# A change to a kernel

A Trainium2 kernel in Tile. Each change is traced through the code before it is run; then its result is given, and at the end why.

## The inputs

From the reference program:

~~~python
D_MODEL = 1024
BATCH = 1
SEQ = 512
DEPTH = 1
MEM_LEN = 256
EPS = 1e-6
SSD_HEADS = 16
SSD_HEAD_DIM = 64
SSD_WIDTH = SSD_HEADS * SSD_HEAD_DIM
SSD_GROUPS = 4
SSD_STATE = 128
CONV_WIDTH = 4
SSD_CHUNK = 128
CONV_CH = SSD_WIDTH + 2 * SSD_GROUPS * SSD_STATE
DA_HEADS = 8
DA_HEAD_DIM = 64
DA_V_DIM = 2 * DA_HEAD_DIM
DA_WIDTH = DA_HEADS * DA_V_DIM
Q_BLOCK = 128
NUM_BUCKETS = 32
MAX_DISTANCE = 128
IN_SIZES = (SSD_WIDTH, CONV_CH, SSD_HEADS, DA_WIDTH, DA_WIDTH, DA_WIDTH)
IN_WIDTH = SSD_WIDTH + CONV_CH + SSD_HEADS + 3 * DA_WIDTH
MIX_WIDTH = SSD_WIDTH + DA_WIDTH
CROSS_HEADS = 4
CROSS_HEAD_DIM = D_MODEL // CROSS_HEADS
D_FF = 2816
kernel_name = 'hymba_ssd_diffattn_macaron_layer'
~~~

The reference program's inputs, by name, type and shape:

~~~text
x: float32 [1, 512, 1024]
mem: float32 [1, 256, 1024]
norm_ffn1_w: float32 [1, 1024]
ffn1_w_in: float32 [1, 1024, 5632]
ffn1_w_out: float32 [1, 2816, 1024]
norm_mix_w: float32 [1, 1024]
w_in_mix: float32 [1, 1024, 6160]
conv_w: float32 [1, 4, 2048]
conv_b: float32 [1, 2048]
dt_bias: float32 [1, 16]
a_log: float32 [1, 16]
d_skip: float32 [1, 16]
ssd_norm_w: float32 [1, 1024]
lambda_q1: float32 [1, 64]
lambda_k1: float32 [1, 64]
lambda_q2: float32 [1, 64]
lambda_k2: float32 [1, 64]
subln_w: float32 [1, 128]
rel_bias: float32 [32, 8]
w_out_mix: float32 [1, 2048, 1024]
norm_cross_w: float32 [1, 1024]
norm_mem_w: float32 [1, 1024]
w_cq: float32 [1, 1024, 1024]
w_ck: float32 [1, 1024, 1024]
w_cv: float32 [1, 1024, 1024]
w_co: float32 [1, 1024, 1024]
norm_ffn2_w: float32 [1, 1024]
ffn2_w_in: float32 [1, 1024, 5632]
ffn2_w_out: float32 [1, 2816, 1024]
norm_final_w: float32 [1024]
~~~

## The kernel

This version passes the check below. Parts that the changes do not touch are left out, as marked.

~~~python
from contextlib import ExitStack, contextmanager
from itertools import chain, islice
import math
import numpy as np
import concourse.bass as bass
import concourse.tile as tile
from concourse import mybir
from concourse.masks import make_identity, make_upper_triangular
F32 = mybir.dt.float32
R32 = mybir.dt.float32r
AF = mybir.ActivationFunctionType
ALU = mybir.AluOpType
AX = mybir.AxisListType
P = 128
T = 512
D = 1024
KT = D // P
NF = 22
MEM = 256
EPS = 1e-6
NPLAIN = 6
THIRDS = ((0, 8), (8, 8), (16, 6))
THIRDS2 = ((0, 6), (6, 8), (14, 8))
NUM_BUCKETS = 32
MAX_DISTANCE = 128
RW = 640
NSLOT = 55
NHALF = 16
LEAD = 4
W = {"h0": 3.4, "hs": 3.3, "hv": 2.08, "hp": 6.75}
W |= {"g0": 8.28, "gc": 0.75, "gx": 0.92, "gb": 2.59, "gs": 0.51, "gt": 2.0, "gd": 6.9, "gy": 0.38, "gq": 11.02, "gn": 6.52}
W |= {"c0": 4.97, "cs": 3.0, "ct": 4.82}
SPLIT, AHEAD = 5, 2
MASKED = 8e30
B11, B12, B21, B22 = range(4)
LAMBDA_INIT = 0.8 - 0.6 * math.exp(-0.3 * 0)
C_FFN1, C_MIX, C_CROSS, C_MEM, C_FFN2, C_SSD = (8 * i for i in range(6))
C_CONVB = 48
C_CONVW = 64
C_SUBLN = 128
C_DSKIP = 129
NPAR = 137
class Order:
    def __init__(self):
        self.t = 0.0
        self.dense = []
        self.chains = []
    def add(self, gen):
        self.dense.append(gen)
    def spawn(self, gen, after=0.0):
        self.chains.append([self.t + after, gen])
    def step(self, c):
        try:
            c[0] = self.t + next(c[1])
        except StopIteration:
            self.chains.remove(c)
# ... lines 57 to 74 left out
def body(tc, a, dbg=None):
# ... lines 76 to 78 left out
    cp = ctx.enter_context(tc.tile_pool(name="cp", bufs=1))
    wp = ctx.enter_context(tc.tile_pool(name="wp", bufs=3))
    sp = ctx.enter_context(tc.tile_pool(name="sp", bufs=NSLOT))
    tiny = ctx.enter_context(tc.tile_pool(name="tiny", bufs=6))
    acc_p = ctx.enter_context(tc.tile_pool(name="accp", bufs=4, space=bass.MemoryType.PSUM))
    aux_p = ctx.enter_context(tc.tile_pool(name="auxp", bufs=4, space=bass.MemoryType.PSUM))
    dram = ctx.enter_context(tc.tile_pool(name="dram", bufs=1, space=bass.MemoryType.DRAM))
    uid = [0]
    def nm(s):
        uid[0] += 1
        return f"{s}_{uid[0]}"
    def s2(s, dt=F32, shape=(P, T)):
        if math.prod(shape[1:]) <= T // 2:
            return sp.tile(list(shape), dt, tag="s1", name=nm(s), bufs=NHALF)
        return sp.tile(list(shape), dt, tag="s2", name=nm(s))
    def s4(s):
        return sp.tile([P, 4, T // 2], F32, tag=s, name=nm(s), bufs=1)
    def small(s, n, bufs=None):
        return tiny.tile([P, n], F32, tag=s, name=nm(s), bufs=bufs)
    def acc(s, shape=(P, T)):
        return acc_p.tile(list(shape), F32, tag="acc", name=nm(s))
    def aux(s, shape=(P, T)):
        return aux_p.tile(list(shape), F32, tag="aux", name=nm(s))
    def dump(name, t):
        if dbg and name in dbg:
            nc.sync.dma_start(dbg[name], t.bitcast(F32) if t.dtype == R32 else t)
    last, start, last_sum, recent, newest, newest_mm = [], [], [], [], [], []
    V, S, G = nc.vector, nc.scalar, nc.gpsimd
    od = Order()
    def mm(out, w, x, start, stop):
        od.t += (1 if w.dtype == R32 else 4) * (x.free_size() + 8) / 2400
        newest_mm[:] = [nc.tensor.matmul(out, w, x, start=start, stop=stop).ins]
    def transpose(out, x):
        od.t += 2 * (P + 8) / 2400
        nc.tensor.transpose(out, x, ident)
    def split_into(hi, lo, src, scale=None):
        if scale is None:
            return (
                S.activation(hi, src, AF.Copy),
                V.tensor_tensor(lo, src, hi.bitcast(F32), ALU.subtract),
            )
        return (
            S.activation(hi, src, AF.Copy, scale=scale),
            V.scalar_tensor_tensor(lo, src, scale, hi.bitcast(F32), ALU.mult, ALU.subtract),
        )
    def split(s, src, scale=None, half=False, n=T):
        if half:
            both = s2(s, R32, (P, 2, T // 2))
            hi, lo = both[:, 0], both[:, 1]
        else:
            hi, lo = s2(s + "h", R32, (P, n)), s2(s + "l", R32, (P, n))
        last[:] = [i.ins for i in split_into(hi, lo, src, scale)]
        return hi, lo
    def load_w(src, n=D):
        raw = wp.tile([P, n], F32, tag="wr", name=nm("wr"), bufs=6)
        nc.sync.dma_start(raw, src)
        hi = wp.tile([P, n], R32, tag="wh", name=nm("wh"))
        lo = wp.tile([P, n], R32, tag="wl", name=nm("wl"))
        with ExitStack() as after:
            for i in start:
                after.enter_context(tc.issue_after(i))
            recent[:] = [i.ins for i in split_into(hi, lo, raw)]
        return hi, lo
    @contextmanager
    def behind(ins):
        with ExitStack() as after:
            for i in ins:
                after.enter_context(tc.issue_after(i))
            yield
    H = T // 2
    S1, S2, S3, S4 = "S1", "S2", "S3", "S4"
    def halves(t):
        return t.rearrange("p (f t) -> p f t", f=2)
    def hl(pair, sl):
        return pair[0][:, sl], pair[1][:, sl]
    def sums_of(b11, b21, b22, b12, pair=None):
        return next(r for r in sums_in_steps(b11, b21, b22, b12, pair) if r)
# ... lines 156 to 169 left out
    def block_sums(k0, gain, blocks):
        fe, fo = s2("fe"), s2("fo")
        V.tensor_scalar(fe, x[k0], par[:, gain + k0 : gain + k0 + 1], None, ALU.mult)
        V.tensor_scalar(fo, x[k0 + 1], par[:, gain + k0 + 1 : gain + k0 + 2], None, ALU.mult)
        return blocks | sums_of(fe[:, :H], fe[:, H:], fo[:, H:], fo[:, :H])
    def of_halves(even, odd):
        lo, hi = slice(0, H), slice(H, T)
        return {"11": hl(even, lo), "12": hl(odd, lo), "22": hl(odd, hi)}
    def add_product(ps, w, xs, which, first, ks=None):
        wh, wl = w
        n = len(xs)
        for f in range(2):
            out = ps[:, f * H : (f + 1) * H]
            for kp in ks or range(n):
                wc = slice((f * n + kp) * P, (f * n + kp + 1) * P)
                xh, xl = xs[kp][which]
                for j, (a_, b_) in enumerate(((wh, xh), (wh, xl), (wl, xh))):
                    od.t += (H + 32) / 2400
                    newest_mm[:] = [nc.tensor.matmul(out, a_[:, wc], b_, start=first and f == 0 and kp == 0 and j == 0, stop=kp == n - 1 and j == 2, skip_group_check=True).ins]
                yield
    def raw_w(src, *more):
        raw = wp.tile([P, D], F32, tag="wr", name=nm("wr"), bufs=6)
        nc.sync.dma_start(raw, src)
        for m in more:
            last_sum[:] = [G.dma_start(raw, m, accum_op=ALU.add).ins]
        return raw
    def split_w(raw):
        hi = wp.tile([P, D], R32, tag="wh", name=nm("wh"))
        lo = wp.tile([P, D], R32, tag="wl", name=nm("wl"))
        newest[:] = [split_into(hi, lo, raw)[0].ins]
        return hi, lo
    def quad(xs, src, ready, fresh=False):
# ... lines 202 to 214 left out
        if fresh:
            n = len(xs)
            yield from add_product(a_ps, w1, xs, "11", True, range(n - 1))
            yield from add_product(e_ps, w5, xs, S1, True, range(n - 1))
            yield from add_product(a_ps, w1, xs, "11", False, range(n - 1, n))
            with behind(second):
                S.activation(b_ps, a_ps, AF.Copy)
            yield from add_product(e_ps, w5, xs, S1, False, range(n - 1, n))
        else:
            yield from add_product(a_ps, w1, xs, "11", True)
            with behind(second):
                S.activation(b_ps, a_ps, AF.Copy)
            yield from add_product(e_ps, w5, xs, S1, True)
        p5 = s2("p5")
        S.activation(p5, e_ps, AF.Copy)
# ... lines 230 to 246 left out
        yield (a_ps, b_ps), (e_ps, c22)
    def mm3(ps, w, x, first, last, wc=slice(None), xc=slice(None)):
        (wh, wl), (xh, xl) = w, x
        mm(ps, wh[:, wc], xh[:, xc], first, False)
        mm(ps, wh[:, wc], xl[:, xc], False, False)
        mm(ps, wl[:, wc], xh[:, xc], False, last)
    def proj(ps, w, xs, ks=None):
        n = len(xs)
        for k in ks or range(n):
            mm3(ps, w, xs[k], k == 0, k == n - 1, wc=slice(k * P, (k + 1) * P))
            yield
    par = cp.tile([P, NPAR], F32, name="par")
    nc.sync.dma_start(par, a["par"])
    x, wa = [], []
    for k in range(KT):
        xk = cp.tile([P, T], F32, name=f"x{k}")
        nc.sync.dma_start(xk, a["xT"][k])
        x.append(xk)
        w = s2("wa")
        nc.sync.dma_start(w, a["f1a"][k])
        wa.append(w)
    ident = cp.tile([P, P], F32, name="ident")
    make_identity(nc, ident)
    ones = cp.tile([P, P], F32, name="ones")
    V.memset(ones, 1.0)
    ones_r = cp.tile([P, P], R32, name="ones_r")
    S.activation(ones_r, ones, AF.Copy)
    for _ in range(7):
        nc.tensor.matmul(acc("init"), ones_r, ones_r[:, None, :].to_broadcast([P, 4, P]), start=True, stop=True)
    mhalf = cp.tile([P, 4], F32, name="mhalf")
    V.memset(mhalf, -0.5)
    euler = cp.tile([P, 1], F32, name="euler")
    V.memset(euler, math.e)
    tri = cp.tile([P, P], F32, name="tri")
    make_upper_triangular(nc, tri, val=1.0)
    triq = cp.tile([P, P], F32, name="triq")
    make_upper_triangular(nc, triq, val=0.25)
    def inv_rms_cols(ps, nb, scale, eps):
        v = small("nv", nb)
        V.tensor_scalar(v, ps, scale, eps, ALU.mult, ALU.add)
        col = small("ncol", nb, bufs=6)
        G.tensor_tensor(col, v, mhalf[:, :nb], ALU.pow)
        return col
    def row_of(col, nb, first, second):
        ch = tiny.tile([P, nb], R32, tag="ch", name=nm("ch"))
        V.tensor_copy(ch, col)
        cl = small("cl", nb)
        V.tensor_tensor(cl, col, ch.bitcast(F32), ALU.subtract)
        pr = aux("nrow", (P, nb * P))
        for j, (eng, c) in enumerate(((first, ch.bitcast(F32)), (second, cl))):
            diag = s2("ndiag", R32, (P, nb, P))
            eng.tensor_tensor(diag, ident[:, None, :].to_broadcast([P, nb, P]), c[:, :, None].to_broadcast([P, nb, P]), ALU.mult)
            with behind(list(newest_mm)):
                mm(pr, ones_r, diag.rearrange("p a b -> p (a b)"), j == 0, j == 1)
        return pr
    class Stat:
        def __init__(self, n_tok=T):
            self.n = n_tok
            self.acc = None
            self.row = None
        def add(self, xk):
            if self.acc is None:
                self.acc = s2("nacc", shape=(P, self.n))
                S.activation(self.acc, xk, AF.Square)
            else:
                sq = s2("nsq", shape=(P, self.n))
                S.activation(sq, xk, AF.Square)
                V.tensor_tensor(self.acc, self.acc, sq, ALU.add)
        def finish(self, apart=2.5):
            nb = self.n // P
            ps = aux("nps", (P, nb))
            for b in range(nb):
                mm(ps[:, b : b + 1], self.acc[:, b * P : (b + 1) * P], ones[:, 0:1], True, True)
            self.col = inv_rms_cols(ps, nb, 1.0 / D, EPS)
            yield apart
            pr = row_of(self.col, nb, V, V)
            self.row = s2("row", shape=(P, nb * P))
            S.activation(self.row, pr, AF.Copy)
    def make_h(k, c):
        return split("hm", x[k], par[:, c + k : c + k + 1])
    def normed(st, c, dst):
        yield from st.finish()
        hf = {}
        for k in range(KT + 1):
            if k < KT:
                hf[k] = s2("hf")
                V.scalar_tensor_tensor(hf[k], x[k], par[:, c + k : c + k + 1], st.row, ALU.mult, ALU.mult)
            if k > 0:
                dst.append(split("hn", hf.pop(k - 1)))
                yield 1.6
    def gated(pg, pu, row):
        gate = s2("gate")
        V.tensor_tensor(gate, pg, row, ALU.mult)
        S.activation(gate, gate, AF.Silu)
        V.tensor_tensor(gate, pu, gate, ALU.mult)
        return gate
    def ffn_quads(xs, wq, st, nq, made, places, sums=None, fresh=False):
        for q in range(nq):
# ... lines 345 to 347 left out
            gs, us = out
            gate, th = s4("gate"), s4("th")
            for i in range(2):
                row = st.row[:, None, i * H : (i + 1) * H].to_broadcast([P, 2, H])
                V.tensor_tensor(gate[:, 2 * i : 2 * i + 2], halves(gs[i]), row, ALU.mult)
            S.activation(gate, gate, AF.Silu)
            for i in range(2):
                V.tensor_tensor(th[:, places[i]], halves(us[i]), gate[:, 2 * i : 2 * i + 2], ALU.mult)
            made(th)
            yield
    def whole_tiles(g):
        def made(th):
            for f in range(2):
                g.append(split("g", th[:, 2 * f : 2 * f + 2].rearrange("p a b -> p (a b)")))
        return made
    BY_TILE = slice(0, None, 2), slice(1, None, 2)
    BY_BLOCK = slice(0, None, 3), slice(1, 3)
    def block_tiles(g, n):
        def steps(th, blocks, apart):
            b11 = [s2("g11" + p_, R32, (P, H)) for p_ in "hl"]
            split_into(*b11, th[:, 0])
            blocks["11"] = tuple(b11)
            yield apart
            for sums in sums_in_steps(*(th[:, i] for i in range(4)), pair=(th[:, 0:2], th[:, 1:3])):
                blocks |= sums or {}
                yield apart
            raw = split("g", th[:, 2:4].rearrange("p a b -> p (a b)"))
            lo, hi = slice(0, H), slice(H, T)
            blocks |= {"22": hl(raw, lo), "12": hl(raw, hi)}
        def made(th):
            g.append({})
            if len(g) < n:
                od.spawn(steps(th, g[-1], 2.9), 2.9)
            else:
                for _ in steps(th, g[-1], 0.0):
                    pass
        return made
    def ffn_first(h, wa):
        ps = [acc("pa"), aux("pa"), acc("pa"), aux("pa")]
        for k in range(KT):
            for n in range(4):
                mm3(ps[n], wa[k], h[k], k == 0, k == KT - 1, wc=slice(n * P, (n + 1) * P))
            yield
        yield ps[0], ps[2]
        yield ps[1], ps[3]
    def ffn1(h, wa, on_final, at_out):
        row4, xs = None, []
        wq, plain = iter(a["f1q"]), a["f1i"]
        for ti, (_, nf) in enumerate(THIRDS):
            g = []
            nq = nf // 2
            if ti == 0:
                for made in ffn_first(h, wa):
                    if made is None:
                        yield
                    else:
                        g.append(split("g", gated(*made, st1.row)))
                row4 = s2("row4")
                V.tensor_scalar(row4, st1.row, 0.5, None, ALU.mult)
                for n in range(NPLAIN - 2):
# ... lines 408 to 410 left out
                    yield from proj(pu, load_w(plain[n][1]), h)
                    g.append(split("g", gated(pg, pu, st1.row)))
                nq -= NPLAIN // 2
            yield from ffn_quads(xs, wq, st1, nq, whole_tiles(g), BY_TILE)
# ... lines 415 to 425 left out
    for k in range(KT):
        h1.append(make_h(k, C_FFN1))
        wa_s.append(split("wa", wa[k]))
    start.extend(last)
    with tc.issue_after(start[0]):
# ... lines 431 to 433 left out
    def beside(ti):
        if ti == 1:
            od.spawn(prepare())
            od.spawn(memory_norm())
        elif ti == 2:
            od.spawn(memory_prep(hm))
    def fin1(o):
        st_mix.add(x[o])
        if o == KT - 1:
            od.spawn(normed(st_mix, C_MIX, h), 3.0)
            od.spawn(block_sums_in_dram(), 10.0)
    od.spawn(st1.finish(), 18.0)
    od.add(ffn1(h1, wa_s, fin1, beside))
    nlam = cp.tile([P, 1], F32, name="nlam")
    wsub = cp.tile([P, 1], F32, name="wsub")
    dskh = cp.tile([P, 8], F32, name="dskh")
    rel_d = dram.tile([8, RW], F32, name="rel_d")
    rel_z = dram.tile([8, P, RW + 1], F32, name="rel_z")
    def prepare():
        lamv = cp.tile([P, 4, 64], F32, name="lamv")
        yield 0.0
        nc.sync.dma_start(lamv, a["lam"].partition_broadcast(P))
        lamp = small("lamp", 64, bufs=2)
        lsum = small("lsum", 2, bufs=1)
# ... lines 458 to 463 left out
        V.tensor_scalar(nlam, nlam, -LAMBDA_INIT, None, ALU.add)
        V.tensor_scalar(wsub, par[:, C_SUBLN : C_SUBLN + 1], 1.0 - LAMBDA_INIT, None, ALU.mult)
        V.tensor_scalar(dskh, par[:, C_DSKIP : C_DSKIP + 8], 0.5, None, ALU.mult)
        rel_sb = s2("rel_sb", shape=(NUM_BUCKETS, 8))
        nc.sync.dma_start(rel_sb, a["rel_bias"])
        hot = [s2("hot", shape=(NUM_BUCKETS, H)) for _ in range(2)]
        for i in range(2):
            nc.sync.dma_start(hot[i], a["hot"][:, i * H : (i + 1) * H])
        rel_far = s2("rel_far", shape=(8, RW - T))
        V.memset(rel_far, MASKED)
        nc.gpsimd.dma_start(rel_d[:, T:], rel_far)
        yield 7.5
        prel = aux("prel", (8, T))
        for i in range(2):
            mm(prel[:, i * H : (i + 1) * H], rel_sb, hot[i], True, True)
        for i in range(2):
            S.activation(hot[i][:8], prel[:, i * H : (i + 1) * H], AF.Copy, scale=-8.0)
            nc.gpsimd.dma_start(rel_d[:, i * H : (i + 1) * H], hot[i][:8])
        nc.gpsimd.dma_start(rel_z[:, :, :RW], rel_d[:, None, :].to_broadcast([8, P, RW]))
    def bc_c(t):
        return t[:, None, :].to_broadcast([P, 4, 16])
    def flat(t):
        return t.rearrange("p a b -> p (a b)")
    def col64(s):
        return cp.tile([P, 4, 16], F32, name=s)
    cum, cdec, dend, dth = col64("cum"), col64("cdec"), col64("dend"), col64("dth")
    cum_d = dram.tile([64, P], F32, name="cum_d")
    def steps_dense():
        wdt = s2("wdt", shape=(P, KT, 16))
        nc.sync.dma_start(wdt, a["wdt"])
        wdts = s2("wdts", R32, (P, KT, 2, 16))
        S.activation(wdts[:, :, 0, :], wdt, AF.Copy)
        V.tensor_tensor(wdts[:, :, 1, :], wdt, wdts[:, :, 0, :].bitcast(F32), ALU.subtract)
        pdt = acc("pdt", (32, T))
        for k in range(KT):
            for j in range(2):
                mm(pdt, wdts[:, k].rearrange("p a b -> p (a b)"), h[k][j], k == 0 and j == 0, k == KT - 1 and j == 1)
            yield
        od.spawn(steps(pdt), 0.0)
    def steps(pdt):
        dtf = s2("dtf", shape=(32, T))
        S.activation(dtf, pdt, AF.Copy)
        ii = s2("ii", shape=(32, 16))
        nc.gpsimd.dma_start(ii, a["ii"])
        hb = s2("hb", shape=(P, 2, 16))
        nc.gpsimd.dma_start(hb, a["hb"].partition_broadcast(P))
        yield 4.5
        pdk = aux("pdk", (P, 4, 16))
        for c in range(4):
            mm(pdk[:, c, :], dtf[:, c * P : (c + 1) * P], ii, True, True)
        dtr, dta, dtz, dte, dtp, la = (s2("dt", shape=(P, 4, 16)) for _ in range(6))
        V.tensor_tensor(dtr, pdk, bc_c(hb[:, 0]), ALU.add)
        S.activation(dta, dtr, AF.Abs)
        S.activation(dte, dta, AF.Exp, scale=-1.0)
        V.tensor_scalar(dtz, dte, 2.0, None, ALU.add)
        V.reciprocal(dtz, dtz)
        V.tensor_tensor(dtz, dtz, dte, ALU.mult)
        V.tensor_tensor(dte, dtz, dtz, ALU.mult)
        V.tensor_scalar(dtp, dte, 1.0 / 19, None, ALU.mult)
        for n in range(17, 2, -2):
            V.scalar_tensor_tensor(dtp, dtp, 1.0 / n, dte, ALU.add, ALU.mult)
        V.scalar_tensor_tensor(dtp, dtp, 1.0, dtz, ALU.add, ALU.mult)
        V.tensor_scalar(dtr, dtr, 0.0, None, ALU.max)
        V.scalar_tensor_tensor(dtr, dtp, 2.0, dtr, ALU.mult, ALU.add)
        dump("dt", dtr)
        ea = small("ea", 16, bufs=1)
        G.tensor_tensor(ea, euler[:, 0:1].to_broadcast([P, 16]), hb[:, 1], ALU.pow)
        V.scalar_tensor_tensor(la, dtr, -1.0, bc_c(ea), ALU.mult, ALU.mult)
        V.tensor_scalar(dth, dtr, 0.5, None, ALU.mult)
        yield 7.5
        pcum = aux("pcum", (P, 2, 64))
        mm(pcum[:, 0], tri, flat(la), True, True)
        mm(pcum[:, 1], ones, flat(la), True, True)
        V.tensor_copy(flat(cum), pcum[:, 0])
        V.tensor_tensor(flat(dend), pcum[:, 1], flat(cum), ALU.subtract)
        S.activation(flat(cdec), pcum[:, 1], AF.Exp)
        S.activation(dend, dend, AF.Exp)
        V.tensor_scalar(dend, dend, 0.5, None, ALU.mult)
        yield 1.5
        pct = aux("pct", (64, P))
        transpose(pct, flat(cum))
        ct_sb = s2("ct_sb", shape=(64, P))
        V.tensor_copy(ct_sb, pct)
        nc.gpsimd.dma_start(cum_d, ct_sb)
        for j in range(2):
            decays(0, j)
        dump("cum", cum)
    ya = [None] * 8
    vs = {}
    def values(hg):
        pv = [acc("pv") for _ in range(4)]
        for kk in range(4):
            w = load_w(a["wv"][hg, kk])
            if kk < 3:
                order = [(k2, tb) for k2 in range(2) for tb in range(4)]
            else:
                order = [(k2, tb) for tb in range(4) for k2 in range(2)]
            for k2, tb in order:
                k = 2 * kk + k2
                mm3(pv[tb], h[k], w, k == 0, k == KT - 1, wc=slice(tb * P, (tb + 1) * P), xc=slice(k2 * T, (k2 + 1) * T))
                yield
        vs[hg] = [split("v", pv[tb]) for tb in range(4)]
    biases = {}
    def ask_bias(hd):
        biases[hd] = s2("bias")
        S.dma_start(biases[hd], bass.AP(rel_z.tensor, rel_z.offset + hd * P * (RW + 1) + P - 1, [[RW, P], [1, T]]))
    def queries_keys(hd):
        if hd == 0:
            ask_bias(0)
        if hd < 7:
            ask_bias(hd + 1)
        pq = acc("pq")
        yield from proj(pq, load_w(a["wq"][hd]), h)
        q = split("q", pq, -1.0)
        pk = acc("pk")
        yield from proj(pk, load_w(a["wk"][hd]), h)
        kq = split("k", pk)
        od.spawn(head(hd, q, kq, biases.pop(hd)), W["h0"])
    def head(hd, q, kq, bias):
        es, w0, w1 = {}, {}, {}
        sm = [small("sm", 4) for _ in range(2)]
        def scores(i):
            n = P * (i + 1)
            ps = [aux("ps") for _ in range(2)]
            for j, (u, w) in enumerate(((0, 0), (0, 1), (1, 0))):
                for c in range(2):
                    pc = slice(64 * c, 64 * c + 64)
                    mm(ps[c][:, :n], q[u][pc, i * P : (i + 1) * P], kq[w][pc, :n], j == 0, j == 2)
            es[i] = []
# ... lines 593 to 598 left out
        def combine(i):
            n = P * (i + 1)
            e = es[i]
            rc = small("rc", 1)
            V.reciprocal(rc, sm[1][:, i : i + 1])
            rl = small("rl", 1)
            V.scalar_tensor_tensor(rl, sm[0][:, i : i + 1], nlam, rc, ALU.mult, ALU.mult)
            V.scalar_tensor_tensor(e[0][:, :n], e[1][:, :n], rl, e[0][:, :n], ALU.mult, ALU.add)
            e.pop()
        def turn(j):
            n = P * (4 - j)
            pt = aux("pt")
            for i in range(j, 4):
                transpose(pt[:, (i - j) * P : (i - j + 1) * P], es[i][0][:, j * P : (j + 1) * P])
            if n <= T // 2:
                both = s2("wt", R32, (P, 2, n))
                w0[j], w1[j] = both[:, 0], both[:, 1]
            else:
                w0[j], w1[j] = s2("wt", R32, (P, n)), s2("wt", R32, (P, n))
            split_into(w0[j], w1[j], pt[:, :n])
        for s in range(6):
# ... lines 620 to 625 left out
            yield W["hs"]
        es.clear()
        while hd // 4 not in vs:
            yield 1.0
        v = vs[hd // 4]
        hs = slice((hd % 4) * P, (hd % 4 + 1) * P)
        po = aux("po")
        for j in range(4):
            mm3(po[:, j * P :], v[j], (w0[j], w1[j]), j == 0, j == 3, wc=hs)
        w0.clear()
        w1.clear()
        of = s2("of")
        S.activation(of, po, AF.Copy)
# ... lines 639 to 648 left out
        V.scalar_tensor_tensor(ev, ss, 1.0 / P, ev, ALU.mult, ALU.add)
        rr = small("rr", 4)
        G.tensor_tensor(rr, ev, mhalf, ALU.pow)
        on = s2("on", shape=(P, 4, P))
        V.tensor_tensor(on, pt.rearrange("p (a b) -> p a b", b=P), rr[:, :, None].to_broadcast([P, 4, P]), ALU.mult)
        yield W["hp"]
        pt = aux("pot")
        for b in range(4):
            transpose(pt[:, b * P : (b + 1) * P], on[:, b])
        ya[hd] = split("ya", pt, wsub)
        dump(f"ya_{hd}", ya[hd][0])
    wcv = []
    def out_attn(hg, o0, o1, prep=False):
        ws = {o: load_w(a["woa"][hg, o], 4 * P) for o in range(o0, o1) if prep}
        yield lambda: all(y is not None for y in ya[4 * hg : 4 * hg + 4])
        heads = ya[4 * hg : 4 * hg + 4]
        for o in range(o0, o1):
            po = acc("pm")
            yield from proj(po, ws.get(o) or load_w(a["woa"][hg, o], 4 * P), heads)
            V.tensor_tensor(x[o], x[o], po, ALU.add)
            if prep and len(wcv) < 2:
                wcv.append(load_w(a["wcv"][len(wcv)]))
        if o1 == KT:
            ya[4 * hg : 4 * hg + 4] = [None] * 4
    def silu2(src):
        th = s2("th2")
        S.activation(th, src, AF.Tanh, scale=0.5)
        V.scalar_tensor_tensor(th, th, 1.0, src, ALU.add, ALU.mult)
        return th
    def xbc_tile(n, dst):
        ps = acc("pxbc")
        yield from proj(ps, load_w(a["wxbc"][n]), h)
        y = s2("conv")
        cw = C_CONVW + 4 * n
        S.activation(y, ps, AF.Identity, bias=par[:, C_CONVB + n : C_CONVB + n + 1], scale=par[:, cw + 3 : cw + 4])
        for j in (2, 1, 0):
            d = 3 - j
            V.scalar_tensor_tensor(y[:, d:], ps[:, : T - d], par[:, cw + j : cw + j + 1], y[:, d:], ALU.mult, ALU.add)
        dst.append(silu2(y))
    ys = [None] * 8
    def group_dense(g):
        bc, xs, zs = [], [], []
        if g == 3:
            od.spawn(memory_prep(hm2, 3.0), 1.0)
        yield from xbc_tile(8 + g, bc)
        yield from xbc_tile(12 + g, bc)
        for j in range(2):
            yield from xbc_tile(2 * g + j, xs)
        od.spawn(group(g, bc[0], bc[1], xs, zs), W["g0"])
        for j in range(2):
            ps = acc("pz")
            yield from proj(ps, load_w(a["wz"][2 * g + j]), h)
            zs.append(silu2(ps))
    rows_of = {}
    def decays(g, j):
        rows_of[g, j], both = [], s4(("gate", "th")[j])
        for hh in range(2):
            r = both[:, 2 * hh : 2 * hh + 2].rearrange("p a (b c) -> p (a b) c", c=P)
            hd = 4 * g + 2 * j + hh
            S.dma_start(r, bass.AP(cum_d.tensor, cum_d.offset + hd * P, [[0, P], [16 * P, 4], [1, P]]))
            rows_of[g, j].append(r)
    def group(g, bt, ct, xs, zs):
        hsl = slice(4 * g, 4 * g + 4)
        def by_head(t):
            return t.rearrange("p c (h e) -> p c h e", e=64)
        pcb = aux("pcb", (P, 4, P))
        for c in range(4):
            mm(pcb[:, c], bt[:, c * P : (c + 1) * P], ct[:, c * P : (c + 1) * P], True, True)
        cbm = s2("cbm", shape=(P, 4, P))
        V.tensor_tensor(cbm, pcb, triq[:, None, :].to_broadcast([P, 4, P]), ALU.mult)
        yield W["gc"]
        xdt, xde = [], []
        for c2 in range(2):
            pt = aux("pxt", (P, 2, 256))
            for c in range(2):
                for j in range(2):
                    transpose(pt[:, c, j * P : (j + 1) * P], xs[j][:, (2 * c2 + c) * P : (2 * c2 + c + 1) * P])
            xd = s2("xdt", shape=(P, 2, 256))
            V.tensor_tensor(by_head(xd), by_head(pt), dth[:, 2 * c2 : 2 * c2 + 2, hsl, None].to_broadcast([P, 2, 4, 64]), ALU.mult)
            nc2 = 2 - c2
            xe = s2("xde", shape=(P, nc2, 256))
            V.tensor_tensor(by_head(xe), by_head(xd[:, :nc2]), dend[:, 2 * c2 : 2 * c2 + nc2, hsl, None].to_broadcast([P, nc2, 4, 64]), ALU.mult)
            xdt.append(xd)
            xde.append(xe)
            yield W["gx"]
        pb = aux("pbt", (P, 3, P))
        for c in range(3):
            transpose(pb[:, c], bt[:, c * P : (c + 1) * P])
        btk = s2("btk", shape=(P, 3, P))
        S.activation(btk, pb, AF.Copy)
        yield W["gb"]
        st = []
        for c in range(3):
            pst = aux("pst", (P, 256))
            mm(pst, btk[:, c], xde[c // 2][:, c % 2], True, True)
            sc = s2("st", shape=(P, 256))
            if c == 0:
                S.activation(sc, pst, AF.Copy)
            else:
                V.tensor_tensor(
                    sc.rearrange("p (h e) -> p h e", e=64),
                    st[-1].rearrange("p (h e) -> p h e", e=64),
                    cdec[:, c, hsl, None].to_broadcast([P, 4, 64]),
# ... lines 752 to 758 left out
        for j in range(2):
            rs = rows_of.pop((g, j))
            py = aux("py")
            e2 = s2("e2")
            for hh in range(2):
                hd = 4 * g + 2 * j + hh
                pp = slice(64 * hh, 64 * hh + 64)
                r = rs[hh]
                S.activation(e2[pp], r[pp].rearrange("p a b -> p (a b)"), AF.Exp)
                for c in range(4):
                    S.activation(r[:, c], r[:, c], AF.Relu, bias=cum[:, c, hd : hd + 1], scale=-1.0)
                S.activation(r, r, AF.Exp, scale=-1.0)
                V.tensor_tensor(r, r, cbm, ALU.mult)
            yield W["gd"] + (W["gt"] if j == 0 else 0.0)
            pf = aux("pf")
            with behind(list(newest_mm)):
                for c in range(1, 4):
                    mm(pf[:, c * P : (c + 1) * P], st[c - 1][:, j * P : (j + 1) * P], ct[:, c * P : (c + 1) * P], True, True)
                for c in range(4):
                    for hh in range(2):
                        pp = slice(64 * hh, 64 * hh + 64)
                        mm(py[pp, c * P : (c + 1) * P], xdt[c // 2][:, c % 2, (2 * j + hh) * 64 : (2 * j + hh + 1) * 64], rs[hh][:, c], True, True)
            if g < 3:
                decays(g + 1, j)
            dsk = dskh[:, 2 * g + j : 2 * g + j + 1]
            V.scalar_tensor_tensor(e2[:, P:], pf[:, P:], 0.5, e2[:, P:], ALU.mult, ALU.mult)
            y = s2("y")
            V.scalar_tensor_tensor(y, xs[j], dsk, py, ALU.mult, ALU.add)
            V.tensor_tensor(y[:, P:], y[:, P:], e2[:, P:], ALU.add)
            dump(f"y_{2*g+j}", y)
            yz.append(y)
            yield W["gy"]
        while len(zs) < 2:
            yield 1.0
        sq = []
        for j in range(2):
            V.tensor_tensor(yz[j], yz[j], zs[j], ALU.mult)
            q_ = s2("ysq")
            S.activation(q_, yz[j], AF.Square)
            sq.append(q_)
        G.tensor_tensor(sq[0], sq[0], sq[1], ALU.add)
        yield W["gq"]
        pn = aux("pn", (P, 4))
        for b in range(4):
            mm(pn[:, b : b + 1], sq[0][:, b * P : (b + 1) * P], ones[:, 0:1], True, True)
        rr = inv_rms_cols(pn, 4, 1.0 / (4 * 256), EPS)
        rh = small("rh", 4)
        V.tensor_scalar(rh, rr, 0.5, None, ALU.mult)
        yield W["gn"]
        pr = row_of(rh, 4, G, G)
        for j in range(2):
            n = 2 * g + j
            V.scalar_tensor_tensor(yz[j], yz[j], par[:, C_SSD + n : C_SSD + n + 1], pr, ALU.mult, ALU.mult)
            ys[n] = split("ys", yz[j])
            dump(f"ys_{n}", ys[n][0])
    st_mem = Stat(MEM)
    ck, cv = [], []
    def memory_tile(k):
        mk = s2("mem", shape=(P, MEM))
        nc.sync.dma_start(mk, a["memT"][k])
        return mk
    def memory_norm():
        mem = [memory_tile(k) for k in range(KT)]
        for mk in mem:
            yield 1.25
            with behind(recent):
                st_mem.add(mk)
        yield 3.0
        yield from st_mem.finish(42.0)
    def memory_prep(dst, apart=2.0):
        mem = [memory_tile(k) for k in range(KT)]
        for k, mk in enumerate(mem):
            with behind(recent):
                dst.append(split("hm", mk, par[:, C_MEM + k : C_MEM + k + 1], True))
            yield apart
    def memory_keys():
        pairs = []
        for n in range(0, KT, 2):
            ps = (aux, acc)[n // 4]("pck", (P, 2, MEM))
            for j in range(2):
                yield from proj(ps[:, j], load_w(a["wck"][n + j]), hm)
            pairs.append(ps)
        hm.clear()
        od.spawn(keys_apart(pairs), 1.0)
        yield lambda: len(h) == KT
    def keys_apart(pairs):
        for ps in pairs:
            kf = s2("ckf", shape=(P, 2, MEM))
            V.tensor_tensor(kf, ps, st_mem.row[:, None, :].to_broadcast([P, 2, MEM]), ALU.mult)
            hi, lo = (s2("ck", R32, (P, 2, MEM)) for _ in range(2))
            split_into(hi, lo, kf)
            ck.extend((hi[:, j], lo[:, j]) for j in range(2))
            yield 2.5
    def memory_values():
        pv = [[acc("pcv") for _ in range(2)] for _ in range(2)]
        def part(k, w, tb, n):
            mm3(pv[tb][n], hm2[k], w, k == 0, k == KT - 1, wc=slice(tb * P, (tb + 1) * P), xc=slice(n * T, (n + 1) * T))
        banks = [(tb, n) for tb in range(2) for n in range(2)]
        for k in range(KT - 2):
            w = wcv[k] if k < len(wcv) else load_w(a["wcv"][k])
            for tb, n in banks:
                part(k, w, tb, n)
                yield
        ws = [load_w(a["wcv"][k]) for k in range(KT - 2, KT)]
        for tb, n in banks:
            for j in range(2):
                part(KT - 2 + j, ws[j], tb, n)
                yield
            if n == 0:
                cv.append([])
            cv[tb].append(split("cv", pv[tb][n], st_mem.col[:, tb : tb + 1]))
        hm2.clear()
    def out_proj(src, wts, ready, update, ahead=AHEAD):
        ps = [acc("pm") for _ in range(ahead)]
        ws = [load_w(wts[o]) for o in range(ahead)]
        yield lambda: all(s is not None for s in src[:6])
        for o in range(ahead):
            yield from proj(ps[o], ws[o], src, range(6))
        yield ready
        for o in range(ahead):
            yield from proj(ps[o], ws[o], src, range(6, 8))
            update(o, ps[o])
        for o in range(ahead, KT):
            po = acc("pm")
            yield from proj(po, load_w(wts[o]), src)
            update(o, po)
    st_c, h_c = Stat(), []
    def upd_c(o, po):
        V.tensor_tensor(x[o], x[o], po, ALU.add)
        h_c.append(make_h(o, C_CROSS))
        st_c.add(x[o])
        dump(f"x2_{o}", x[o])
        if o == KT - 1:
            h.clear()
            od.spawn(islice(st_c.finish(), 1), 3.0)
    hm, hm2 = [], []
    od.add(memory_keys())
    od.add(queries_keys(0))
    od.add(steps_dense())
    od.add(values(0))
    for hd in range(1, 4):
        od.add(queries_keys(hd))
    od.add(group_dense(0))
    od.add(out_attn(0, 0, 8))
    od.add(values(1))
    for hd in range(4, 8):
        od.add(queries_keys(hd))
    od.add(group_dense(1))
    od.add(out_attn(1, 0, SPLIT))
    od.add(group_dense(2))
    od.add(group_dense(3))
    od.add(out_attn(1, SPLIT, 8, True))
    od.add(memory_values())
    od.add(out_proj(ys, a["wos"], lambda: all(y is not None for y in ys), upd_c))
    oc = [None] * 8
    def cross_dense(hd):
        ps = [acc("pcq") for _ in range(2)]
        for j in range(2):
            yield from proj(ps[j], load_w(a["wcq"][2 * hd + j]), h_c)
        q = [split("cq", ps[j], 0.0625) for j in range(2)]
        od.spawn(cross(hd, q), W["c0"])
    def cross(hd, q):
        pth = [None, None]
        es = [None, None]
        for s in range(3):
            if s < 2:
                ps = aux("pcs", (P, 2, MEM))
                for i in range(2):
                    for j in range(2):
                        qs = slice((2 * s + i) * P, (2 * s + i + 1) * P)
                        mm3(ps[:, i], q[j], ck[2 * hd + j], j == 0, j == 1, wc=qs)
                mx = small("cmx", 2)
                V.tensor_reduce(mx, ps, axis=AX.X, op=ALU.max, negate=True)
                col = st_c.col[:, 2 * s : 2 * s + 2]
                V.tensor_tensor(mx, mx, col, ALU.mult)
                sm = small("csm", 2)
                e = es[s] = s2("ce", shape=(P, 2, MEM))
                for i in range(2):
# ... lines 937 to 942 left out
            if s > 0:
                e = es[s - 1]
                pt = aux("cpt", (P, 2, 2 * P))
                for kb in range(2):
                    for i in range(2):
                        transpose(pt[:, kb, i * P : (i + 1) * P], e[:, i, kb * P : (kb + 1) * P])
                pth[s - 1] = split("pth", pt.rearrange("p a b -> p (a b)"))
                yield W["ct"]
        for j in range(2):
            po = aux("pco")
            f = 2 * hd + j
            for i2 in range(2):
                for kb in range(2):
                    mm3(po[:, i2 * 256 : i2 * 256 + 256], cv[kb][f // 4], pth[i2], kb == 0, kb == 1, wc=slice((f % 4) * P, (f % 4 + 1) * P), xc=slice(kb * 256, kb * 256 + 256))
            oc[f] = split("oc", po)
    st_2, xs_2, half = Stat(), [], {}
    def upd_2(o, po):
        V.tensor_tensor(x[o], x[o], po, ALU.add)
        gain = par[:, C_FFN2 + o : C_FFN2 + o + 1]
        if o % 2:
            h, l = split("hm", x[o], gain)
            half["12"], half["22"] = hl((h, l), slice(0, H)), hl((h, l), slice(H, T))
            xs_2.append(block_sums(o - 1, C_FFN2, dict(half)))
        else:
# ... lines 967 to 970 left out
        if o == 4:
            od.spawn((0.5 for _ in turn(0)), 1.0)
        if o == KT - 1:
            od.spawn(st_2.finish(8.0), 5.0)
    for hd in range(4):
        od.add(cross_dense(hd))
    od.add(out_proj(oc, a["wco"], lambda: all(y is not None for y in oc), upd_2))
    def turn(n):
        pt = [aux("pxf") for _ in range(4)]
        for j in range(4):
            for tb in range(4):
                transpose(pt[tb][:, j * P : (j + 1) * P], x[4 * n + j][:, tb * P : (tb + 1) * P])
        for tb in range(4):
            S.activation(x[4 * n + tb], pt[tb], AF.Copy)
            yield
    isum = [[dram.tile([P, D], F32, name=f"isum{g}{t}") for t in range(2)] for g in range(NF // 2)]
    wsum = [[dram.tile([P, nf // 2 * T], F32, name=f"wsum{c}{t}") for t in range(4)] for c, (_, nf) in enumerate(THIRDS2)]
    def block_sums_in_dram():
        jobs = []
        for c, (f0, nf) in enumerate(THIRDS2):
            gs = range(f0 // 2, (f0 + nf) // 2)
            jobs += [(isum[g][0], a["f2q"][g][0], a["f2q"][g][1]) for g in gs]
            jobs += [(isum[g][1], a["f2q"][g][2], isum[g][0]) for g in gs]
            blocks, sums = a[f"f2b{c}"], wsum[c]
            for t, (to, more) in enumerate(((blocks[B12], blocks[B11]), (blocks[B12], blocks[B22]), (blocks[B22], sums[0]), (blocks[B21], sums[2]))):
                for k in range(0, nf // 2 * T, D):
                    ks = slice(k, min(k + D, nf // 2 * T))
                    jobs.append((sums[t][:, ks], to[:, ks], more[:, ks]))
        for n in range(len(jobs) + LEAD):
            if n < len(jobs):
                nc.sync.dma_start(jobs[n][0], jobs[n][1])
                yield 5.0
            if n >= LEAD:
# ... lines 1004 to 1006 left out
    def out_blocks(c, g, col4, ncol4, last):
# ... lines 1008 to 1010 left out
        def fetch(of, part):
            raw = wp.tile([P, (part[1] - part[0]) * T], F32, tag="wr", name=nm("wr"), bufs=6)
            nc.sync.dma_start(raw, of[:, part[0] * T : part[1] * T])
            return raw
        def weights(of, part, raw=None):
            raw = raw or fetch(of, part)
            w = raw.shape[1]
            hi = wp.tile([P, w], R32, tag="wh", name=nm("wh"))
            lo = wp.tile([P, w], R32, tag="wl", name=nm("wl"))
            split_into(hi, lo, raw)
            return hi, lo
        def some(ps, w, which, part, t, first):
            ts = slice(t * P, (t + 1) * P)
            for k in range(*part):
                (wh, wl), (gh, gl) = w, g[k][which]
                ws = slice((k - part[0]) * T, (k - part[0] + 1) * T)
                for j, (a_, b_) in enumerate(((gh, wh), (gl, wh), (gh, wl))):
                    od.t += (T + 8) / 2400
                    newest_mm[:] = [nc.tensor.matmul(ps, a_[:, ts], b_[:, ws], start=first and k == 0 and j == 0, stop=k == n - 1 and j == 2, skip_group_check=True).ins]
                yield
        def product(ps, of, which, first=False):
            for part in parts:
                w = weights(of, part)
                for t in range(2):
                    yield from some(ps[t], w, which, part, t, first)
        def update(tb, half_, src, sign=1, done=True):
            col = (col4 if sign > 0 else ncol4)[:, tb : tb + 1]
            V.scalar_tensor_tensor(x[4 * half_ + tb], src, col, x[4 * half_ + tb], ALU.mult, ALU.add)
            if last is not None and done:
                last[0](tb, half_)
# ... lines 1041 to 1044 left out
        if c == 0:
            nc.tensor.matmul(b_ps[1], ones_r, ones_r[:, None, :].to_broadcast([P, 4, P]), start=True, stop=True)
        sums = wsum[c]
        both = [product(a_ps, blocks[B11], "11", True), product(e_ps, sums[0], S1, True)]
        for _ in parts:
            for m in both:
                for _ in range(2 * 2):
                    if next(m, 1) is None:
                        yield
        for m in both:
            yield from m
        u2 = []
# ... lines 1057 to 1081 left out
    def at_last(parts, blocks, sums, e_ps, b_ps, fetch, weights, some, update, store):
        first, second = parts
        s4, t4 = ([fetch(of, part) for part in parts] for of in (blocks[B22], sums[3]))
        ws = [weights(None, part, raw) for part, raw in zip(parts, s4)]
        wt = [weights(None, first, t4[0])]
        for w, part in zip(ws, parts):
# ... lines 1088 to 1100 left out
    def ffn2():
# ... lines 1102 to 1118 left out
        def store(tb):
            rr = root[tb]
            S.activation(x[tb], x[tb], AF.Copy, scale=rr)
            V.tensor_scalar(x[4 + tb], x[4 + tb], rr, None, ALU.mult)
            nc.sync.dma_start(a["out"][tb][:, T:], x[4 + tb])
            (nc.sync if tb < 3 else S).dma_start(a["out"][tb][:, :T], x[tb])
        for c, (_, nf) in enumerate(THIRDS2):
            g = []
            yield from ffn_quads(xs_2, wq, st_2, nf // 2, block_tiles(g, nf // 2), BY_BLOCK, in_sums, c == 0)
# ... lines 1128 to 1142 left out
def rel_buckets():
    n = np.arange(T - 1, -1, -1)
    max_exact = NUM_BUCKETS // 2
    nf = np.maximum(n, 1).astype(np.float32)
    large = max_exact + (
        np.log(nf / np.float32(max_exact)) / np.float32(math.log(MAX_DISTANCE / max_exact)) * np.float32(NUM_BUCKETS - max_exact)
    ).astype(np.int32)
    bucket = np.where(n < max_exact, n, np.minimum(large, NUM_BUCKETS - 1))
    return (np.arange(NUM_BUCKETS)[:, None] == bucket[None, :]).astype(np.float32)
def layout(i):
    def tiles(w):
        k, n = w.shape
        return np.ascontiguousarray(w.reshape(k // P, P, n // P, P).transpose(2, 1, 0, 3).reshape(n // P, P, k))
    def cols(v):
        return v.reshape(-1, P).T
    d = {}
    d["xT"] = np.ascontiguousarray(i["x"][0].T).reshape(KT, P, T)
    d["memT"] = np.ascontiguousarray(i["mem"][0].T).reshape(KT, P, MEM)
    for n, s in (("1", "ffn1"), ("2", "ffn2")):
        wi = tiles(i[f"{s}_w_in"][0]).reshape(2 * NF, P, KT // 2, 2, P)
# ... lines 1163 to 1170 left out
        wo = i[f"{s}_w_out"][0]
        for t, (f0, nf) in enumerate(THIRDS if n == "1" else THIRDS2):
            part = wo[f0 * P : (f0 + nf) * P]
            if n == "1":
# ... lines 1175 to 1189 left out
    for n in ("q", "k", "o"):
        d[f"wc{n}"] = tiles(i[f"w_c{n}"][0])
    d["wcv"] = np.ascontiguousarray(i["w_cv"][0].reshape(KT, P, D))
    par = [cols(i[n].reshape(-1)) for n in ("norm_ffn1_w", "norm_mix_w", "norm_cross_w", "norm_mem_w", "norm_ffn2_w", "ssd_norm_w", "conv_b")]
    par.append(i["conv_w"][0].reshape(4, 16, P).transpose(2, 1, 0).reshape(P, 64))
    par.append(cols(i["subln_w"].reshape(-1)))
    par.append(np.repeat(i["d_skip"][0].reshape(8, 2), 64, axis=1).T)
    w1 = i["ffn1_w_in"][0].reshape(KT, P, 2, NF * P)
    d["f1a"] = np.ascontiguousarray(w1[:, :, :, : 2 * P]).reshape(KT, P, 4 * P)
    d["par"] = np.ascontiguousarray(np.concatenate(par, axis=1))
    d["final"] = np.ascontiguousarray(i["norm_final_w"].reshape(2, T))
    d["lam"] = np.stack([i[n][0] for n in ("lambda_q1", "lambda_k1", "lambda_q2", "lambda_k2")])
# ... lines 1202 to 1206 left out
def kernel(**inputs):
# ... lines 1208 to 1211 left out
    for name, v in layout({k: np.asarray(v) for k, v in inputs.items()}).items():
        arrays[f"in_{name}"] = v
        aps[name] = nc.dram_tensor(f"in_{name}", v.shape, mybir.dt.from_np(v.dtype), kind="ExternalInput").ap()
    aps["out"] = nc.dram_tensor("out", (4, P, D), F32, kind="ExternalOutput").ap()
# ... lines 1216 to 1220 left out
~~~

## The check

Each version is built for the chip and then run in the instruction-level simulator with its race detector on. The run must end, and the outputs must be finite and agree with the reference within bounds. A version can fail by a data race, a semaphore race, a deadlock, NaN or inf, wrong values, a read of memory that it has not written, or a refusal by the build. The simulator fills memory that was never written with NaN and refuses most reads of bytes that still belong to an earlier tile. Tile gives a tile its slot at its first write; tiles of one tag take their slots in the order in which the code first writes them, while other ready work may be reordered; a deadlock over slots is found when the kernel is built.

## Change 1, to the kernel above

~~~diff
--- before.py
+++ after.py
@@ -540,8 +540,10 @@
         S.activation(dend, dend, AF.Exp)
         V.tensor_scalar(dend, dend, 0.5, None, ALU.mult)
         yield 1.5
+        by_hd = s2("by_hd", shape=(P, 16, 4))
+        V.tensor_copy(by_hd.rearrange("p h c -> p c h"), cum)
         pct = aux("pct", (64, P))
-        transpose(pct, flat(cum))
+        transpose(pct, flat(by_hd))
         ct_sb = s2("ct_sb", shape=(64, P))
         V.tensor_copy(ct_sb, pct)
         nc.gpsimd.dma_start(cum_d, ct_sb)
@@ -688,8 +690,6 @@
     ys = [None] * 8
     def group_dense(g):
         bc, xs, zs = [], [], []
-        if g == 3:
-            od.spawn(memory_prep(hm2, 3.0), 1.0)
         yield from xbc_tile(8 + g, bc)
         yield from xbc_tile(12 + g, bc)
         for j in range(2):
@@ -701,12 +701,9 @@
             zs.append(silu2(ps))
     rows_of = {}
     def decays(g, j):
-        rows_of[g, j], both = [], s4(("gate", "th")[j])
-        for hh in range(2):
-            r = both[:, 2 * hh : 2 * hh + 2].rearrange("p a (b c) -> p (a b) c", c=P)
-            hd = 4 * g + 2 * j + hh
-            S.dma_start(r, bass.AP(cum_d.tensor, cum_d.offset + hd * P, [[0, P], [16 * P, 4], [1, P]]))
-            rows_of[g, j].append(r)
+        both = s4(("gate", "th")[j]).rearrange("p a (b c) -> p (a b) c", c=P)
+        S.dma_start(both, bass.AP(cum_d.tensor, cum_d.offset + (4 * g + 2 * j) * 4 * P, [[0, P], [1, 8 * P]]))
+        rows_of[g, j] = [both[:, 4 * hh : 4 * hh + 4] for hh in range(2)]
     def group(g, bt, ct, xs, zs):
         hsl = slice(4 * g, 4 * g + 4)
         def by_head(t):
@@ -838,7 +835,6 @@
             for j in range(2):
                 yield from proj(ps[:, j], load_w(a["wck"][n + j]), hm)
             pairs.append(ps)
-        hm.clear()
         od.spawn(keys_apart(pairs), 1.0)
         yield lambda: len(h) == KT
     def keys_apart(pairs):
@@ -852,7 +848,7 @@
     def memory_values():
         pv = [[acc("pcv") for _ in range(2)] for _ in range(2)]
         def part(k, w, tb, n):
-            mm3(pv[tb][n], hm2[k], w, k == 0, k == KT - 1, wc=slice(tb * P, (tb + 1) * P), xc=slice(n * T, (n + 1) * T))
+            mm3(pv[tb][n], hm[k], w, k == 0, k == KT - 1, wc=slice(tb * P, (tb + 1) * P), xc=slice(n * T, (n + 1) * T))
         banks = [(tb, n) for tb in range(2) for n in range(2)]
         for k in range(KT - 2):
             w = wcv[k] if k < len(wcv) else load_w(a["wcv"][k])
@@ -867,7 +863,7 @@
             if n == 0:
                 cv.append([])
             cv[tb].append(split("cv", pv[tb][n], st_mem.col[:, tb : tb + 1]))
-        hm2.clear()
+        hm.clear()
     def out_proj(src, wts, ready, update, ahead=AHEAD):
         ps = [acc("pm") for _ in range(ahead)]
         ws = [load_w(wts[o]) for o in range(ahead)]
@@ -891,7 +887,7 @@
         if o == KT - 1:
             h.clear()
             od.spawn(islice(st_c.finish(), 1), 3.0)
-    hm, hm2 = [], []
+    hm = []
     od.add(memory_keys())
     od.add(queries_keys(0))
     od.add(steps_dense())
~~~

### Trace

1. The diff, hunk by hunk.
 - `steps`: new tile `by_hd` `(P, 16, 4)` (tag `s1`), filled by a VectorE copy from `cum`. The transpose into `pct` now reads it, so `ct_sb` and `cum_d` get another row order.
 - `group_dense`: the spawn of `memory_prep(hm2, 3.0)` at `g == 3` goes.
 - `decays`: two DMAs per call become one over the whole `s4` tile (tag `gate` or `th`). `rows_of` holds two slices of it.
 - `memory_keys`: `hm.clear()` goes.
 - `memory_values`: reads `hm[k]`, then clears `hm`. The name `hm2` is removed.

2. Shapes of the copy. `by_hd.rearrange("p h c -> p c h")` is `[P, 4, 16]` with steps 1 and 4, and `cum` is `[P, 4, 16]`. They match element for element, and both are F32 in SBUF. The view starts at partition 0 and its partition step is one row, since only free dimensions are permuted. The copy writes all 64 elements, so the transpose reads no unwritten byte.

3. Row numbering. `flat(by_hd)` puts (h, c) at column 4h + c.
 - The transpose gives `pct` `[64, P]`, with row 4h + c holding the cumulative values of head h, chunk c.
 - `ct_sb` carries it to `cum_d`. The old row was 16c + h.
 - Does any printed reader still use the old order? `decays` is the only printed reader of `cum_d`. `group` reads `cum`, `cdec`, `dend` and `dth` directly, and those keep `[P, 4, 16]`.

4. The new DMA source. Its offset is `(4 * g + 2 * j) * 4 * P`, with 1024 contiguous elements broadcast over partitions.
 - g=0, j=0: rows 0 to 7, which are heads 0 and 1, chunks 0 to 3 each.
 - g=1, j=1: offset 6 * 512 = 3072, rows 24 to 31, heads 6 and 7.
 - g=3, j=1: offset 14 * 512 = 7168, ending at 8192 = 64 * 128, exactly the end of `cum_d`.
 Nothing runs out of bounds.

5. The destination. `s4` gives `[P, 4, 256]`, and the rearrangement with c=128 gives `[P, 8, 128]`, contiguous in each partition.
 - Slice hh takes blocks 4hh to 4hh+3. The old view `both[:, 2*hh:2*hh+2]` covered the same bytes.
 - Block 4hh + c receives head `4*g + 2*j + hh`, chunk c, which is what `r[:, c]` with `cum[:, c, hd : hd + 1]` expects. Values agree.
 - The destination has dims 128, 8, 128 and the source 128, 1024. Does that mismatch matter? Element counts and linear order agree. Nothing printed shows whether the builder insists on equal ranks, and the Trainium skill does not say. This stays a small build risk.

6. Is the one larger DMA ordered? `ct_sb` goes to `cum_d` by the gpsimd queue, then the scalar queue reads `cum_d`. The Trainium skill's DMA page says that two DMAs are ordered only by a wait on the first one's completion semaphore. `cum_d` is a tracked DRAM tile, the hand-built AP names its tensor, and the read follows the write in the code, so the wait is generated. For g+1 the new `gate` or `th` tile takes the slot after the last reader of the old one, the `py` matmuls. `decays(g + 1, j)` comes after those matmuls in the code. The order holds.

7. The `s1` tag. `by_hd` has 64 elements per partition, so it takes one of 16 half slots. Its only reader is the transpose on the next lines, which needs no later `s1` tile. The removed `memory_prep` call no longer takes eight `mem` half tiles near group 3. Pressure falls there.

8. The `hm` list. `memory_prep(hm)` is spawned at `ti == 2` and appends 8 pairs in order. `memory_keys` projects with `hm[0]` to `hm[7]`. With the clear gone, `memory_values` finds the same 8 entries, made from the same `memT` tiles and `C_MEM` gains as the old `hm2`. `part(k, ...)` slices `wc` 0:128 and 128:256 of each 256-wide half, which fits. The last use is `part(7, ...)`, before the new clear. No printed line reads `hm2` any more.

9. Slots of `s2`. Each `hm` entry is `(P, 2, 256)`, 512 elements, hence one full slot and eight in all. They now live from ffn1's end until `memory_values`. Does the live set pass 55?
 - Around head 7: `h` 16, `hm` 8, `vs[1]` 8, `ys` 0 and 1 4, `ya` 4 and 5 4, new q and k 4, bias 1, and head 6 with `es` and `wt` about 8. That is about 53.
 - More than two heads in flight would exceed it. A `queries_keys` takes 2 * 24 * 520/2400 = 10.4 µs, and a head's own matmuls and transposes add about 7. So heads are about 17 µs apart, while one lasts about 32. About two overlap.

10. More points of the same count.
 - `group_dense(1)`: `h` 16, `hm` 8, `vs[1]` 8, `ys` 4, `ya` 6, head 7 8, `bc` and conv tiles 3 or 4: about 54.
 - After head 7 ends: `h` 16, `hm` 8, `ys` 4, `ya` 8, group 1 about 12, next group's tiles 4: about 52.
 - Start of `group_dense(3)`: `h` 16, `hm` 8, `ya` 8, `ys` 8, group 2 about 12, `bc` 2 or 3: about 55.
 The old code reached a similar load a little later in that phase, once `hm2` had filled. The count is at the edge. A small excess can be only a delay, if the older tiles' last readers need no later `s2` tile. It is a deadlock if they do. Parts of `head` and `group` are left out, so no cycle can be established.

11. SBUF space is unchanged, since `NSLOT` and `NHALF` stay as they were and no new `cp` tile appears.

12. Timing of the Python chains. Without the spawned `memory_prep`, `od.chains` is shorter. `memory_values` no longer depends on that chain having finished. With `hm` complete from the start, a partly filled list cannot cause an index failure.

13. Weighing. The layout change is consistent in writer, DMA and readers, and the memory tiles are the same values. The riskiest new access is `memory_values` reading `hm[k]` held across every head. The missing clear closes it as to contents, and the counts of steps 9 and 10, at or just under 55, close it only narrowly as to slots. A slot deadlock at build is the main remaining danger, and the DMA rank mismatch is a lesser one. The forecast is a pass, with modest confidence.

Verdict before the run: it passes the check (chance of passing: 56 in 100).

### Result

The version deadlocked.

~~~text
DeadlockException: Deadlock detected!
Tile gate_1040_5469 (needed by I-5470, InstDMACopy from kernel.py::705) is waiting for a slot of tag 'gate' of pool 'sp' (bufs=1); all of that tag's slots are held by gate_736_4258.
Tile th_1057_5561 (needed by I-5562, InstDMACopy from kernel.py::705) is waiting for a slot of tag 'th' of pool 'sp' (bufs=1); all of that tag's slots are held by th_737_4260.
Tile ql_852_4705 (needed by I-4707, InstTensorScalarPtr from kernel.py::122) is waiting for a slot of tag 's2' of pool 'sp' (bufs=55); all of that tag's slots are held by bias_752_4336, bias_776_4451, bias_815_4590, ck_645_3916, ck_646_3917, ck_648_3934, ck_649_3935, ck_657_3964, ck_658_3965, ck_660_3982, ck_661_3983, ec_834_4652, ec_845_4691, hm_525_3319, hm_526_3334, hm_533_3361, hm_540_3389, hm_541_3404, hm_548_3432, hm_555_3460, hm_556_3475, hnh_599_3680, hnh_602_3698, hnh_608_3725, hnh_611_3747, hnh_618_3775, hnh_624_3802, hnh_627_3824, hnh_633_3850, hnl_600_3681, hnl_603_3699, hnl_609_37 [cut]
Tile pxbc_957_5075 (needed by I-5082, InstMatmult from kernel.py::110) is waiting for a slot of tag 'acc' of pool 'accp' (bufs=4); all of that tag's slots are held by pk_853_4708, pq_816_4592, pxbc_890_4839, pxbc_925_4964.
Tile wh_998_5266 (needed by I-5268, InstActivation from kernel.py::117) is waiting for a slot of tag 'wh' of pool 'wp' (bufs=3); all of that tag's slots are held by wh_959_5078, wh_976_5149, wh_990_5222.
Tile wr_1045_5496 (needed by I-5497, InstDMACopy from kernel.py::134) is waiting for a slot of tag 'wr' of pool 'wp' (bufs=6); all of that tag's slots are held by wr_1012_5330, wr_1020_5359, wr_1028_5401, wr_1032_5421, wr_1036_5441, wr_997_5264.
If the tiles on a line above must be live at the same time, raise bufs= for their tag or give some of them another tag.
  line 1212, in kernel: with tile.TileContext(nc) as tc:
~~~

## Trying a fix

The `s2` line of the message lists eight `hm` tiles and eight `ck` tiles among the 55 holders, with three `bias` tiles, before it is cut. Steps 9 and 10 of the trace count one bias and leave out `ck`: `keys_apart` makes four hi/lo pairs, kept for `cross`. Adding 8 to their 53 to 55 gives 61 to 63. Reading `hm[k]` in `memory_values` set this off: `memory_values`, the last reader of `hm`, comes after all heads and groups, so it cannot release slots that `ql_852_4705` needs first. A repair can free those eight during the heads. Eight more slots cost 16 KiB; `sp`, `wp` and `x` already take 198 of about 208 KiB. Running `memory_values` early would hold eight `cv` tiles instead. So `hm` is cleared and refilled at group 3.

~~~diff
--- before.py
+++ after.py
@@ -691,4 +691,6 @@
     def group_dense(g):
         bc, xs, zs = [], [], []
+        if g == 3:
+            od.spawn(memory_prep(hm, 3.0), 1.0)
         yield from xbc_tile(8 + g, bc)
         yield from xbc_tile(12 + g, bc)
@@ -836,4 +838,5 @@
                 yield from proj(ps[:, j], load_w(a["wck"][n + j]), hm)
             pairs.append(ps)
+        hm.clear()
         od.spawn(keys_apart(pairs), 1.0)
         yield lambda: len(h) == KT
~~~

The eight `s2` slots are free from `memory_keys` until group 3, as in the passing kernel, and the refill keeps its old place and spacing. The single list `hm`, the reordered `cum_d` and the single DMA per `decays` call stay. The only extra slot is the brief `by_hd` in `s1`. The failing build already traced that DMA; its values have not yet been simulated. That leaves a small risk. Chance of passing: 93 in 100.

The patched version passed the check.

The run confirms that the deadlock is gone and the merged DMA's values agree; the patched version was not run on a chip. The patch cures the fault for the check and gives up reuse of the split memory tiles. Neither hunk was tested alone. Two numbers in the first cause are off: step 10 says "about 52", so the sums are 60 to 63, and only step 9 lists "bias 1".

## Why change 1 failed

When all slots of a tag are held, a new tile waits until an earlier tile's last reader is done, and tiles of one tag are first written in code order. `memory_values` accumulates into `pcv` tiles of tag `acc`, which come after `pxbc_957_5075` in that order. That tile waits for an `acc` slot while `pq_816_4592` is held. By the names and their numbers, `ql_852_4705` is the low part split from that `pq`, and it is the tile that waits for an `s2` slot. The last reads of `hm` therefore wait on the very tile that needs a slot, and cannot release theirs. Before the change, the projections in `memory_keys` were the last reads of `hm`, ahead of every head. `h` and `ck` then held 24 slots and left 31; keeping `hm` left 23.

On a chip. The build stops while the instructions are being ordered, so no program exists and nothing reaches a chip.

The trace in hindsight. Step 9 asked the right question, "Does the live set pass 55?", but left out `hi, lo = (s2("ck", R32, (P, 2, MEM)) for _ in range(2))`. Each such tile has 512 elements, so it takes a full slot. Its sum of 53 becomes 61, and step 10's 54, 52 and 55 become 62, 60 and 63. All exceed 55, while the old code at head 7 stands at 53 by the same estimate.

Step 9 also began too late and counted one bias, although `queries_keys` asks for the bias of `hd + 1` while earlier heads may still hold theirs. The stall likely comes near head 3's queries, before `vs[1]` exists.

Step 10 let an excess pass as perhaps "only a delay". The printed queue order, with `memory_values` added after every `queries_keys`, argues against that. Step 10's comparison with the old code fits only group 3, where `hm2` fills: at head 7 and in group 1 the old code held neither `hm` nor `hm2`. Step 13 did name the slot danger, but closed it "narrowly" on counts that lack `ck`. Its lesser danger, the DMA rank mismatch, is settled: the patched version keeps that DMA and passed.

To carry over. When a change moves a tile list's last read past other work, add its slots to every tile of the same tag that lives through that stretch, including results made from it such as `ck`. Count from the first point of the stretch, and check whether the releasing read depends on the waiting instruction, be it through data, through the slots of another tag or through the order of an engine.
